# A change to a kernel

A Trainium2 kernel in Tile for eight cores. Each change is traced through the code before it is run; then its result is given, and at the end why.

## The reference

~~~python
import math
import jax, jax.numpy as jnp
from jax import lax
import numpy as np
D_MODEL = 1024
BATCH = 1
SEQ = 1024
DEPTH = 1
RET_WIDTH = D_MODEL
RET_HEADS = 8
RET_HEAD_DIM = RET_WIDTH // RET_HEADS
RET_CHUNK = 128
ROPE_BASE = 10000.0
LRU_WIDTH = D_MODEL
LRU_BLOCKS = 8
LRU_BLOCK_DIM = LRU_WIDTH // LRU_BLOCKS
LRU_C = 8.0
CONV_WIDTH = 4
MIX_WIDTH = RET_WIDTH + LRU_WIDTH
IN_SPLITS = (RET_WIDTH, 2 * RET_WIDTH, 3 * RET_WIDTH, 4 * RET_WIDTH, 4 * RET_WIDTH + LRU_WIDTH)
IN_WIDTH = 4 * RET_WIDTH + 2 * LRU_WIDTH
NORM_EPS = 1e-6
kernel_name = "hybrid_retention_rglru_parallel_heads"
def rms_norm(x, g):
    x32 = x.astype(jnp.float32)
    y = x32 * lax.rsqrt(jnp.mean(x32 * x32, axis=-1, keepdims=True) + NORM_EPS)
    return (y * g.astype(jnp.float32)).astype(x.dtype)
def rotary(x):
    T, d = x.shape[1], x.shape[-1]
    inv_freq = ROPE_BASE ** (-jnp.arange(0, d, 2, dtype=jnp.float32) / d)
    ang = jnp.arange(T, dtype=jnp.float32)[:, None] * inv_freq[None, :]
    cos = jnp.cos(ang)[None, :, None, :]
    sin = jnp.sin(ang)[None, :, None, :]
    x1, x2 = x[..., : d // 2], x[..., d // 2:]
    return jnp.concatenate([x1 * cos - x2 * sin, x1 * sin + x2 * cos], axis=-1)
def chunkwise_retention(q, k, v):
    B, T, H, d = q.shape
    C = RET_CHUNK
    nc = T // C
    log_g = jnp.log1p(-jnp.exp2(-5.0 - jnp.arange(H, dtype=jnp.float32)))
    idx = jnp.arange(C, dtype=jnp.float32)
    rel = idx[:, None] - idx[None, :]
    decay_mat = jnp.where(rel[None] >= 0,
                          jnp.exp(jnp.maximum(rel, 0.0)[None] * log_g[:, None, None]), 0.0)
    zeta = jnp.exp((C - 1 - idx)[None, :] * log_g[:, None])
    xi = jnp.exp((idx + 1)[None, :] * log_g[:, None])
    chunk_decay = jnp.exp(C * log_g)
    qc = q.reshape(B, nc, C, H, d)
    kc = k.reshape(B, nc, C, H, d)
    vc = v.reshape(B, nc, C, H, d)
    scores = jnp.einsum('bnqhd,bnkhd->bnhqk', qc, kc) * decay_mat[None, None]
    intra = jnp.einsum('bnhqk,bnkhe->bnqhe', scores, vc)
    kv = jnp.einsum('bnkhd,hk,bnkhe->nbhde', kc, zeta, vc)
    def step(state, kv_n):
        new_state = chunk_decay[None, :, None, None] * state + kv_n
        return new_state, state
    _, prev_states = lax.scan(step, jnp.zeros((B, H, d, d), jnp.float32), kv)
    prev_states = jnp.moveaxis(prev_states, 0, 1)
    cross = jnp.einsum('bnqhd,bnhde->bnqhe', qc, prev_states) * xi.T[None, None, :, :, None]
    return (intra + cross).reshape(B, T, H, d)
def group_norm_heads(o):
    mu = jnp.mean(o, axis=-1, keepdims=True)
    var = jnp.mean(jnp.square(o - mu), axis=-1, keepdims=True)
    return (o - mu) * lax.rsqrt(var + NORM_EPS)
def causal_depthwise_conv(x, w, b):
    T = x.shape[1]
    xp = jnp.pad(x, ((0, 0), (CONV_WIDTH - 1, 0), (0, 0)))
    out = b[None, None, :]
    for j in range(CONV_WIDTH):
        out = out + xp[:, j:j + T, :] * w[j][None, None, :]
    return out
def block_diag_linear(x, w, b):
    B, T, _ = x.shape
    xb = x.reshape(B, T, LRU_BLOCKS, LRU_BLOCK_DIM)
    y = jnp.einsum('btni,nio->btno', xb, w) + b[None, None]
    return y.reshape(B, T, LRU_WIDTH)
def rg_lru(x, gate_a_w, gate_a_b, gate_x_w, gate_x_b, lru_lambda):
    r = jax.nn.sigmoid(block_diag_linear(x, gate_a_w, gate_a_b))
    i = jax.nn.sigmoid(block_diag_linear(x, gate_x_w, gate_x_b))
    log_a = -LRU_C * r * jax.nn.softplus(-lru_lambda)[None, None, :]
    a = jnp.exp(log_a)
    mult = jnp.sqrt(jnp.maximum(1.0 - jnp.exp(2.0 * log_a), 0.0))
    b = mult * (i * x)
    def combine(left, right):
        a_l, b_l = left
        a_r, b_r = right
        return a_l * a_r, a_r * b_l + b_r
    _, h = lax.associative_scan(combine, (a, b), axis=1)
    return h
def setup_float32(seed: int = 0) -> dict:
    key = jax.random.key(0)
    ks = jax.random.split(key, 14)
    f32 = jnp.float32
    x = jax.random.normal(ks[0], (BATCH, SEQ, D_MODEL), f32)
    norm_in_g = 1.0 + 0.05 * jax.random.normal(ks[1], (D_MODEL,), f32)
    w_in = jax.random.normal(ks[2], (D_MODEL, IN_WIDTH), f32) * D_MODEL ** -0.5
    conv_w = jax.random.normal(ks[3], (CONV_WIDTH, LRU_WIDTH), f32) * CONV_WIDTH ** -0.5
    conv_b = 0.01 * jax.random.normal(ks[4], (LRU_WIDTH,), f32)
    gate_a_w = jax.random.normal(ks[5], (LRU_BLOCKS, LRU_BLOCK_DIM, LRU_BLOCK_DIM), f32) * LRU_BLOCK_DIM ** -0.5
    gate_a_b = 0.01 * jax.random.normal(ks[6], (LRU_BLOCKS, LRU_BLOCK_DIM), f32)
    gate_x_w = jax.random.normal(ks[7], (LRU_BLOCKS, LRU_BLOCK_DIM, LRU_BLOCK_DIM), f32) * LRU_BLOCK_DIM ** -0.5
    gate_x_b = 0.01 * jax.random.normal(ks[8], (LRU_BLOCKS, LRU_BLOCK_DIM), f32)
    a_c = jax.random.uniform(ks[9], (LRU_WIDTH,), f32, minval=0.9, maxval=0.999)
    a0 = a_c ** (1.0 / LRU_C)
    lru_lambda = jnp.log(a0) - jnp.log1p(-a0)
    w_out = jax.random.normal(ks[10], (MIX_WIDTH, D_MODEL), f32) * MIX_WIDTH ** -0.5
    norm_out_g = 1.0 + 0.05 * jax.random.normal(ks[11], (D_MODEL,), f32)
    return {"x": x, "norm_in_g": norm_in_g, "w_in": w_in, "conv_w": conv_w, "conv_b": conv_b,
            "gate_a_w": gate_a_w, "gate_a_b": gate_a_b, "gate_x_w": gate_x_w, "gate_x_b": gate_x_b,
            "lru_lambda": lru_lambda, "w_out": w_out, "norm_out_g": norm_out_g}
def reference_float32(x, norm_in_g, w_in, conv_w, conv_b, gate_a_w, gate_a_b, gate_x_w, gate_x_b,
              lru_lambda, w_out, norm_out_g):
    B, T, _ = x.shape
    f32 = jnp.float32
    h = x
    for _layer in range(DEPTH):
        xn = rms_norm(h, norm_in_g)
        proj = jnp.einsum('btd,de->bte', xn, w_in).astype(f32)
        q, k, v, g_ret, x_lru, g_lru = jnp.split(proj, IN_SPLITS, axis=-1)
        q = rotary(q.reshape(B, T, RET_HEADS, RET_HEAD_DIM))
        k = rotary(k.reshape(B, T, RET_HEADS, RET_HEAD_DIM)) * RET_HEAD_DIM ** -0.5
        v = v.reshape(B, T, RET_HEADS, RET_HEAD_DIM)
        o_ret = group_norm_heads(chunkwise_retention(q, k, v)).reshape(B, T, RET_WIDTH)
        y_ret = o_ret * jax.nn.silu(g_ret)
        xc = causal_depthwise_conv(x_lru, conv_w.astype(f32), conv_b.astype(f32))
        o_lru = rg_lru(xc, gate_a_w.astype(f32), gate_a_b.astype(f32), gate_x_w.astype(f32),
                       gate_x_b.astype(f32), lru_lambda.astype(f32))
        y_lru = o_lru * jax.nn.silu(g_lru)
        mixed = jnp.concatenate([y_ret, y_lru], axis=-1).astype(x.dtype)
        h = h + jnp.einsum('bte,ed->btd', mixed, w_out)
    return rms_norm(h, norm_out_g)
_drawn_inputs = setup_float32
def setup_float32(seed=0):
    import zlib
    import numpy as np
    out = dict(_drawn_inputs(seed))
    spreads = {}
    factors = {'conv_b': 2.954, 'gate_a_b': 64.0, 'gate_x_b': 64.0}
    for name, (base, spread) in spreads.items():
        noise = np.random.default_rng([zlib.crc32(name.encode()), seed]).standard_normal(out[name].shape)
        drawn = base * np.exp(spread * noise) if base else spread * noise
        out[name] = __import__('jax').numpy.asarray(drawn.astype(out[name].dtype))
    for name, factor in factors.items():
        out[name] = (out[name] * factor).astype(out[name].dtype)
    return out
def setup_inputs():
    return {k: jnp.asarray(v).astype(jnp.bfloat16) for k, v in setup_float32(0).items()}
def reference(**inputs):
    out = reference_float32(**{k: v.astype(jnp.float32) for k, v in inputs.items()})
    return jax.tree.map(lambda v: v.astype(jnp.bfloat16), out)
~~~

## The kernel

This version passes the check below. Parts that the changes do not touch are left out, as marked.

~~~python
import numpy as np
import ml_dtypes
import concourse.bass as bass
import concourse.tile as tile
from concourse import mybir
F32 = mybir.dt.float32
BF = mybir.dt.bfloat16
ALU = mybir.AluOpType
ACT = mybir.ActivationFunctionType
ALL = ("core_a", "core_b", "hbm")
T = 1024
D = 1024
C = 128
P = 256
PIECES = [(0, 256), (256, 256), (512, 256), (768, 128), (896, 128)]
NP = len(PIECES)
NT = P // C
NB = T // P
M0 = P // 8
EPS = 1e-6
STRIDE = 9.0
# ... lines 22 to 28 stand in the diff
class Op:
# ... lines 30 to 36 stand in the diff
            users[d].append(o)
    path = {}
    def down(o):
        if o.name not in path:
            path[o.name] = o.lead + o.dur + o.tail + LAT + max([down(u) for u in users[o.name]], default=0.0)
        return path[o.name]
    rank = {o.name: bias[o.p] - down(o) + RANK.get(o.name, 0.0) for o in ops}
    slot_time = {k: [0.0] * v for k, v in slots.items()}
    engine = {e: start for e in "PADGM"}
    wait = {o.name: len(o.deps) for o in ops}
    when = {o.name: o.lead for o in ops}
    ready = [o for o in ops if not o.deps]
    out, pe_ops = [], []
    while ready:
        best = None
        for o in ready:
            t = when[o.name]
            if o.alloc:
                free = slot_time[o.alloc.split(":")[0]]
# ... lines 56 to 62 left out
        _, o, t = best
        ready.remove(o)
        if o.alloc:
            free = slot_time[o.alloc.split(":")[0]]
# ... lines 67 to 81 left out
        if o.fn is not None:
            out.append((t, len(out), o.fn))
    if warm is not None:
        pe_ops.sort()
        for (t0, d), (t1, _) in zip(pe_ops, pe_ops[1:]):
            a, b = max(t0 + d, warm[1]()), t1 - 0.15
            if b - a > 0.3:
                out.append((a, len(out), lambda k=int((b - a) / 0.21): warm[0](k)))
    out.sort(key=lambda e: e[:2])
    return [e[2] for e in out]
def input_shard_spec():
    return {
        "conv_w": (None, ALL),
        "conv_b": (ALL,),
        "gate_a_w": (ALL, None, None),
        "gate_a_b": (ALL, None),
# ... lines 98 to 105 stand in the diff
    inv = 10000.0 ** (-np.arange(0, C, 2, dtype=np.float64) / C)
    ang = np.arange(T, dtype=np.float64)[None, :] * inv[:, None]
    cos = np.concatenate([np.cos(ang), np.cos(ang)], 0)
    sin = np.concatenate([np.sin(ang), -np.sin(ang)], 0)
# ... lines 110 to 112 left out
    i = np.arange(P)
    scale = C ** -0.5
    dec = np.zeros((8, C, NT * (NT + 1) // 2 * C + P))
# ... lines 116 to 132 left out
def kernel(tc, ins, outs):
# ... lines 134 to 139 left out
    NSC = dec_np.shape[2] - P
    with (
        tc.sbuf_pool(name="const", bufs=1) as cp,
        tc.sbuf_pool(name="work", bufs=2) as wp,
        tc.psum_pool(name="ps", bufs=1) as pp,
    ):
        x_sb = cp.tile([C, 2, D], BF, name="x_sb")
        xo = cp.tile([(NB - 1) * M0, D], BF, name="xo")
        wg = cp.tile([C, 8, 6, C], BF, name="wg")
# ... lines 149 to 164 stand in the diff
        gin = cp.tile([C, 8], BF, name="gin")
        nb = cp.tile([C, 2], F32, name="nb")
        sp = cp.tile([C, 2], F32, name="sp")
# ... lines 168 to 179 stand in the diff
        xv = x[0].rearrange("(t p) d -> p t d", p=C)
        wv = ins["w_in"].rearrange("(k p) (s c) -> p k s c", p=C, s=6)
        S = [dict() for _ in PIECES]
        G = {}
        def row(name):
# ... lines 185 to 197 stand in the diff
            nc.scalar.dma_start(out=x_sb[:, 0, :], in_=xv[:, 0, :])
            nc.scalar.dma_start(out=x_sb[:, 1, :], in_=xv[:, 1, :])
            nc.scalar.dma_start(out=prow[:], in_=ins["norm_in_g"].rearrange("(k p) -> k p", p=C))
            nc.scalar.preload_act_table_set("natural_log_exp_and_others")
            nc.sync.dma_start(
                out=xo[:],
                in_=x[0].rearrange("(q r i) d -> q r i d", q=NB, r=8)[1:, bass.ds(pid, 1), :, :])
            load_w(4)
            nc.sync.dma_start(out=prow2[0:4, :], in_=ins["conv_w"][:, :])
            load_w(0)
            nc.sync.dma_start(out=prow2[7:8, :], in_=row("lru_lambda"))
            load_w(1)
# ... lines 210 to 219 stand in the diff
                                    fill=0.0, base=0, channel_multiplier=1)
            nc.gpsimd.dma_start(out=prow2[4:5, :], in_=row("conv_b"))
            nc.gpsimd.dma_start(out=prow2[5:6, :], in_=ins["gate_a_b"][:, :])
            nc.gpsimd.dma_start(out=prow2[6:7, :], in_=ins["gate_x_b"][:, :])
            nc.vector.memset(wide[:], 0.0)
            nc.vector.memset(ones[:], 1.0 / C)
            nc.vector.memset(eps[:], EPS)
            nc.vector.memset(one[:], 1.0)
            nc.vector.memset(xl[:, 0:3], 0.0)
            pw = pp.tile([C, 512], F32, name="ph", bufs=1)
            def warm(k):
# ... lines 231 to 237 stand in the diff
            HD = D // 2
            def rstd(i, n=C, bias=eps):
                nc.scalar.activation(rs[i][:n], ss[i][:n], ACT.Ln, bias=bias[:n], scale=1.0 / D)
                nc.scalar.activation(rs[i][:n], rs[i][:n], ACT.Exp, scale=-0.5)
            def tr(i, n=C, tag="pj", bufs=3):
                pt = [pp.tile([C, 8, C], BF, name=tag, bufs=bufs), None]
                pt[1] = pt[0] if i == 2 else pp.tile([C, 8, C], BF, name="pgt", bufs=2)
                for k in range(8):
                    nc.tensor.transpose(pt[k // KD][:, k, :n], xs[i][:n, k * C:(k + 1) * C], ident[:n, :n])
                return pt
            def evac(i, pt):
                nc.vector.tensor_tensor(xn0[0][:, :, i * C:(i + 1) * C], pt[0][:, 0:KD, :],
                                        gin[:, 0:KD].unsqueeze(2).broadcast_to([C, KD, C]), op=ALU.mult)
# ... lines 251 to 273 stand in the diff
        def proj(p, s, dst):
            t0, n = PIECES[p]
            b, o = t0 // P, t0 % P
            for k in range(8):
# ... lines 278 to 285 stand in the diff
        def piece(cc, p):
            t0, n = PIECES[p]
            nt = n // C
            tsl = slice(t0, t0 + n)
            H = C // 2
            Q = S[p]
            def ps(name, shape, bufs):
                return pp.tile(shape, F32, name=name, bufs=bufs)
            def sb(name, shape, dt=F32):
                Q[name] = wp.tile(shape, dt, name=name)
                return Q[name]
            def xl_proj():
                Q["px"] = ps("pj", [C, n], 3)
                if p == 0:
                    for t in range(nt):
# ... lines 301 to 306 left out
            def xl_evac():
                nc.scalar.activation(xl[:, 3 + t0:3 + t0 + n], Q["px"][:], ACT.Copy)
            def qk_proj():
                Q["pq"] = ps("pj", [C, 2, n], 3)
                proj(p, 0, Q["pq"][:, 0, :])
            def k_proj():
                proj(p, 1, Q["pq"][:, 1, :])
            def qk_evac():
                nc.scalar.activation(sb("qk", [C, 2, n], BF)[:], Q["pq"][:], ACT.Copy)
            def conv():
                cv = sb("cv", [C, n])
                nc.vector.tensor_scalar(cv[:], xl[:, t0:t0 + n], pf[:, 8:9], pf[:, 12:13], op0=ALU.mult, op1=ALU.add)
                sb("xc", [C, n], BF)
                for j in range(1, 4):
                    dst = cv if j < 3 else Q["xc"]
# ... lines 322 to 331 stand in the diff
                    nc.tensor.matmul(Q["pg"][:, i, :], lhsT=gw[:, i, :], rhs=Q["xc"][:], start=True, stop=True)
            def eg_exp():
                sb("eg", [C, 2, n])
                for i in range(2):
                    nc.scalar.activation(Q["eg"][:, i, :], Q["pg"][:, i, :], ACT.Exp, bias=nb[:, i:i + 1], scale=-1.0)
            def rope_a():
                rb, qk = sb("rb", [C, 2, n], BF), Q["qk"]
                nc.vector.tensor_tensor(rb[:H], qk[H:], rope[H:, 1:2, tsl].broadcast_to([H, 2, n]), op=ALU.mult)
                nc.vector.tensor_tensor(rb[H:], qk[:H], rope[:H, 1:2, tsl].broadcast_to([H, 2, n]), op=ALU.mult)
            def rope_b():
                eng = nc.gpsimd if POOL_ROPE[p] else nc.vector
                eng.tensor_tensor(sb("ra", [C, 2, n], BF)[:], Q["qk"][:], rope[:, 0:1, tsl].broadcast_to([C, 2, n]), op=ALU.mult)
            def rope_c():
                nc.vector.tensor_tensor(Q["ra"][:], Q["ra"][:], Q["rb"][:], op=ALU.add)
            def qx():
                if p > 0:
                    nc.gpsimd.tensor_tensor(sb("qx", [C, n], BF)[:], Q["ra"][:, 0, :], dec[:, NSC:NSC + n], op=ALU.mult)
            def eg_clamp():
                clamp(Q["eg"][:])
# ... lines 351 to 363 stand in the diff
                for j in range(nt):
                    w = n - j * C
                    nc.tensor.matmul(Q["psc"][:, off:off + w], lhsT=Q["ra"][:, 1, j * C:(j + 1) * C],
                                     rhs=Q["ra"][:, 0, j * C:n], start=True, stop=True)
                    off += w
                Q["off"] = off
            def kT():
                if p < NP - 1:
                    Q["pk"] = pp.tile([C, 8, C], BF, name="ps", bufs=1)
                    for j in range(nt):
                        nc.tensor.transpose(Q["pk"][:, j, :], Q["ra"][:, 1, j * C:(j + 1) * C], ident[:])
            def decay():
                nc.vector.tensor_tensor(sb("sc", [C, Q["off"]], BF)[:], Q["psc"][:], dec[:, 0:Q["off"]], op=ALU.mult)
            def kz():
                if p < NP - 1:
# ... lines 379 to 384 left out
            def o_mm():
                Q["po"] = ps("po", [C, 2, n], 1)
                po = Q["po"]
                if p > 0:
                    nc.tensor.matmul(po[:, 0, :], lhsT=S[p - 1]["sb"][:], rhs=Q["qx"][:], start=True, stop=False)
# ... lines 390 to 411 left out
                    nc.vector.tensor_copy(sb("sb", [C, C], BF)[:], state[:])
# ... lines 413 to 431 left out
            def scan():
# ... lines 433 to 435 left out
                nc.vector.tensor_tensor_scan(sb("h", [C, n])[:], Q["a"][:], Q["m"][:], init, op0=ALU.mult, op1=ALU.add)
            def o_sq():
                nc.scalar.activation(sb("o2", [C, n], BF)[:], Q["po"][:, 0, :], ACT.Square)
            def var_mm():
                nc.tensor.matmul(Q["po"][:, 1, :], lhsT=ones[:], rhs=Q["o2"][:], start=True, stop=True)
            def var_ln():
                nc.scalar.activation(sb("lv", [C, n])[:], Q["po"][:, 1, :], ACT.Ln, bias=eps[:])
            def tg_exp():
                nc.scalar.activation(sb("tg", [C, 2, n])[:], Q["pgt"][:], ACT.Exp, scale=-1.0)
            def tg_clamp():
                clamp(Q["tg"][:])
            def tg_ln():
                nc.scalar.activation(Q["tg"][:], Q["tg"][:], ACT.Ln)
            def gl_exp():
                nc.scalar.activation(Q["tg"][:, 1, :], Q["tg"][:, 1, :], ACT.Exp, scale=-1.0)
# ... lines 451 to 458 stand in the diff
                nc.scalar.activation(Q["lv"][:], Q["lv"][:], ACT.Exp, scale=-1.0)
# ... lines 460 to 465 stand in the diff
            def act(w, bias=0):
                return 0.09 + w / 1200 + 0.094 * bias
            def dve(w, rate=1.0):
                return 0.08 + w / (960 * rate)
            def mm(cols):
                return 0.000512 * cols
            pj = 8 * mm(n)
            xr = "xn%d" % (t0 // P)
            offw = nt * (nt + 1) // 2 * C
            last = p == NP - 1
            prev = p - 1
            L = []
            def op(fn, eng, dur, deps, alloc=None, free=(), extra=()):
                L.append(Op(f"{fn.__name__}.{p}", eng, dur, [f"{d}.{p}" for d in deps] + list(extra), fn, p,
                            alloc, free))
# ... lines 481 to 486 left out
            op(gates, "P", 2 * mm(n), ["conv"], "pj:pg")
            op(eg_exp, "A", 2 * act(n, 1), ["gates"], free=["pj:pg"])
            op(eg_clamp, "D", dve(2 * n, 2), ["eg_exp"])
            op(eg_ln, "A", act(2 * n), ["eg_clamp"])
            op(r_exp, "A", act(n), ["eg_ln"])
            op(a_exp, "A", act(n, 1), ["r_exp"], extra=["par2"])
            op(m_sq, "G", 0.1 + n / 440, ["a_exp"])
            op(m_one, "D", dve(n, 2), ["m_sq"])
            op(m_ln, "A", act(n), ["m_one"])
            op(m_mix, "D", dve(n), ["m_ln"])
            op(m_exp2, "A", act(n), ["m_mix"])
            op(u_mul, "G", 0.1 + n / 440, ["m_exp2"])
            op(scan, "D", dve(2 * n), ["u_mul", "a_exp"], extra=[f"scan.{prev}"] if p else [])
            op(rope_a, "D", 2 * dve(2 * n, 2), ["qk_evac"], extra=["rope0"])
# ... lines 501 to 510 stand in the diff
            op(gl_proj, "P", pj, ["gr_proj"], extra=[xr, "w5"])
            op(tg_exp, "A", act(2 * n), ["gl_proj"])
            op(tg_clamp, "D", dve(2 * n, 2), ["tg_exp"])
            op(tg_ln, "A", act(2 * n), ["tg_clamp"])
            op(gl_exp, "A", act(n), ["tg_ln"])
            op(gl_mul, "D", dve(n), ["gl_exp"])
            op(y_lru, "G", 0.1 + n / 440, ["gl_mul", "scan"])
            op(o_mm, "P", mm(offw + n), ["v_evac", "decay", "qx"], "po:po", extra=[f"st_cast.{prev}"] if p else [])
            if not last:
                op(kT, "P", mm(n), ["rope_c"], "ps:pk")
                op(kz, "D", nt * 0.19, ["kT"], free=["ps:pk"])
                op(kv_mm, "P", mm(n), ["kz", "v_evac"], "ps:pkv")
                op(kv_upd, "D", 0.26, ["kv_mm"], free=["ps:pkv"], extra=[f"st_cast.{prev}"] if p else [])
                op(st_cast, "D", 0.14, ["kv_upd"])
            op(o_sq, "A", act(n), ["o_mm"])
            op(var_mm, "P", mm(n), ["o_sq"])
            op(var_ln, "A", act(n, 1), ["var_mm"])
            op(e_mix, "D", dve(n), ["var_ln", "tg_ln"])
# ... lines 529 to 543 stand in the diff
                    Q["left"] = [len(YW[p])] * nt
                first = Q["left"][t] == len(YW[p])
# ... lines 546 to 569 stand in the diff
                nc.scalar.activation(Q["st"][:], Q["st"][:], ACT.Ln, bias=eps[:], scale=1.0 / D)
# ... lines 571 to 577 stand in the diff
                        Q["st"][:, t:t + 1], None, op0=ALU.mult)
                nc.sync.dma_start(out=out[0, t0:t0 + n, :].rearrange("(t p) c -> p t c", p=C), in_=ot[:])
# ... lines 580 to 593 stand in the diff
                Op(f"fsum.{p}", "D", 0.09, [f"hx.{p}"], fsum, p),
                Op(f"frs.{p}", "A", 0.45, [f"fsum.{p}"], frs, p),
                Op(f"fmul.{p}", "D", 0.4 * nt, [f"frs.{p}"], fmul, p),
                Op(f"outx.{p}", "M", 1.56 * f, [f"fmul.{p}"], None, p, lead=1.0, tail=1.0),
            ]
            return L
        def setup(cc, H):
            def own_a():
                nc.scalar.activation(H["xs"][2][:H["no"]], xo[:], ACT.Square, accum_out=H["ss"][2][:H["no"]])
                H["rstd"](2, H["no"])
            def own_b():
                nc.vector.tensor_scalar(H["xs"][2][:H["no"]], xo[:], H["rs"][2][:H["no"]], None, op0=ALU.mult)
            def own_c():
                G["pt2"] = H["tr"](2, H["no"])[0]
            def own_d():
                for b in range(1, NB):
                    nc.vector.tensor_tensor(xns[b][:], G["pt2"][:, :, (b - 1) * M0:b * M0],
                                            gin[:].unsqueeze(2).broadcast_to([C, 8, M0]), op=ALU.mult)
            def own_e():
                exchange(cc, xnb[1], xns[1], cc.sems[1])
                nc.gpsimd.dma_start(out=rope[:, :, P:T], in_=rope_d[:, :, P:T])
# ... lines 615 to 629 stand in the diff
                nc.scalar.activation(sp[:, 0:1], pf[:, 15:16], ACT.Abs)
                nc.scalar.activation(sp[:, 0:1], sp[:, 0:1], ACT.Exp, scale=-1.0)
                nc.scalar.activation(sp[:, 0:1], sp[:, 0:1], ACT.Ln, bias=one[:])
            def par_d():
                nc.vector.tensor_tensor(csp[:], sp[:, 0:1], sp[:, 1:2], op=ALU.add)
                nc.vector.tensor_scalar(csp[:], csp[:], -8.0, None, op0=ALU.mult)
# ... lines 636 to 642 stand in the diff
                Op("own_c", "P", 0.45, ["own_b"], own_c, 0, "pj:pt2"),
                Op("own_d", "D", 1.02, ["own_c"], own_d, 0, None, ["pj:pt2"]),
                Op("own_e", "G", 3.0, ["own_d"], own_e, 0),
                ev("dma0", 13.4),
# ... lines 647 to 653 stand in the diff
                Op("wo", "-", 0.0, ["wox"], None, 0),
                Op("par_a", "P", 0.05, ["p2"], par_a, 0, "ps:pp2"),
                Op("par_b", "D", 0.45, ["par_a"], par_b, 0, None, ["ps:pp2"]),
                Op("par", "-", 0.0, ["par_b"], None, 0),
                Op("par_c", "A", 0.7, ["par_b"], par_c, 0),
                Op("par_d", "D", 0.5, ["par_c"], par_d, 0),
                Op("par2", "-", 0.0, ["par_d"], None, 0),
            ]
        with tc.collective(replica_groups=[list(range(8))], sems=NB + 2 * NP + 1,
                           shared_outs=[t[:] for t in xnb[1:] + sum(yall, []) + hall]) as cc, tc.manual_schedule():
            H = head()
            ops = setup(cc, H)
            for p in range(NP):
                ops += piece(cc, p) + outp(cc, p)
# ... lines 668 to 670 left out
            bias = {}
# ... lines 672 to 675 left out
            tail = {}
            def warm(k):
                if "pw" not in tail:
                    tail["pw"] = pp.tile([C, 2, P], F32, name="pgt", bufs=2)
                for _ in range(k):
                    nc.tensor.matmul(tail["pw"][:, 0, :], lhsT=ones[:], rhs=wide[:, 0:P], start=True, stop=True)
            times = {}
            for fn in schedule(ops, bias, {"pj": 3, "ps": 1, "po": 1, "pgt": 2, "ph": 1},
                               warm=(warm, lambda: times[f"y_ret2.{NP - 2}"] + 0.5), times=times):
                fn()
~~~

## The check

Each version is built for the chip and then run in the instruction-level simulator with its race detector on. The run must end, and the outputs must be finite and agree with the reference within bounds. A version can fail by a data race, a semaphore race, a deadlock, NaN or inf, wrong values, a read of memory that it has not written, or a refusal by the build. The simulator fills memory that was never written with NaN and refuses most reads of bytes that still belong to an earlier tile. Tile gives a tile its slot at its first write; tiles of one tag take their slots in the order in which the code first writes them, while other ready work may be reordered; a deadlock over slots is found when the kernel is built.

## Change 1, to the kernel above

~~~diff
--- before.py
+++ after.py
@@ -22,7 +22,9 @@
 POOL_ROPE = [True, True, True, False, False]
 RANK = {}
 EARLY = [False] * NP
+SPLIT = [n == P for _, n in PIECES]
 YW = [(2,)] * (NP - 1) + [(1, 1)]
+START = 6.9
 LAT = 0.13
 ALPHA = 0.0
 KD = 5
@@ -30,7 +32,7 @@
     def __init__(self, name, eng, dur, deps, fn, p, alloc=None, free=(), lead=0.0, tail=0.0):
         self.name, self.eng, self.dur, self.deps, self.fn, self.p = name, eng, dur, deps, fn, p
         self.alloc, self.free, self.lead, self.tail = alloc, list(free), lead, tail
-def schedule(ops, bias, slots, start=7.5, warm=None, times=None):
+def schedule(ops, bias, slots, start=START, warm=None, times=None):
     users = {o.name: [] for o in ops}
     for o in ops:
         for d in o.deps:
@@ -98,8 +100,8 @@
         "gate_x_w": (ALL, None, None),
         "gate_x_b": (ALL, None),
         "lru_lambda": (ALL,),
-        "w_out": (None, ALL),
-        "norm_out_g": (ALL,),
+        "w_out": (None, ("core_b", "hbm")),
+        "norm_out_g": (("core_b", "hbm"),),
     }
 def _tables():
     half = C // 2
@@ -149,16 +151,20 @@
         rope = cp.tile([C, 2, T], BF, name="rope")
         dec = cp.tile([C, NSC + P], BF, name="dec")
         vec = cp.tile([C, NT + 2], F32, name="vec")
-        wo = cp.tile([C, 16, C], BF, name="wo")
+        wo = cp.tile([C, 16, 2 * C], BF, name="wo")
+        wo2 = cp.tile([C, 16, C], BF, name="wo2")
         gw = cp.tile([C, 2, C], BF, name="gw")
-        xres = cp.tile([C, 8, C], BF, name="xres")
-        gout = cp.tile([C, C], BF, name="gout")
+        xres = cp.tile([C, sum(SPLIT), 2 * C], BF, name="xres")
+        xres2 = cp.tile([C, NP - sum(SPLIT), C], BF, name="xres2")
+        gout = cp.tile([C, 2 * C], BF, name="gout")
+        gout2 = cp.tile([C, C], BF, name="gout2")
+        wvc = cp.tile([C, 8, C], BF, name="wvc")
+        wvm = cp.tile([C, 8], F32, name="wvm")
         prow = cp.tile([8, C], BF, name="prow")
         prow2 = cp.tile([8, C], BF, name="prow2")
         ident = cp.tile([C, C], BF, name="ident")
         ones = cp.tile([C, C], BF, name="ones")
         wide = cp.tile([C, 512], BF, name="wide")
-        cmat = cp.tile([C, C], BF, name="cmat")
         eps = cp.tile([C, 1], F32, name="eps")
         one = cp.tile([C, 1], F32, name="one")
         pf = cp.tile([C, 16], F32, name="pf")
@@ -168,12 +174,13 @@
         csp = cp.tile([C, 1], F32, name="csp")
         state = cp.tile([C, C], F32, name="state")
         xl = cp.tile([C, 3 + T], BF, name="xl")
-        ysend = [[cp.tile([C, w * n], BF, name=f"ysend{p}_{i}") for i, w in enumerate(YW[p])]
-                 for p, (_, n) in enumerate(PIECES)]
-        yall = [[cp.tile([C, 8, w * n], BF, name=f"yall{p}_{i}") for i, w in enumerate(YW[p])]
+        ysend = [[cp.tile([C, 8, 2, n // 2] if SPLIT[p] else [C, w * n], BF, name=f"ysend{p}_{i}")
+                  for i, w in enumerate(YW[p])] for p, (_, n) in enumerate(PIECES)]
+        yall = [[cp.tile([C, 8, n if SPLIT[p] else w * n], BF, name=f"yall{p}_{i}") for i, w in enumerate(YW[p])]
                 for p, (_, n) in enumerate(PIECES)]
-        hsend = [cp.tile([C, n // 2 + n // C], F32, name=f"hsend{p}") for p, (_, n) in enumerate(PIECES)]
-        hall = [cp.tile([C, 8, n // 2 + n // C], F32, name=f"hall{p}") for p, (_, n) in enumerate(PIECES)]
+        HS = [1 if SPLIT[p] else n // C for p, (_, n) in enumerate(PIECES)]
+        hsend = [cp.tile([C, n // 2 + HS[p]], F32, name=f"hsend{p}") for p, (_, n) in enumerate(PIECES)]
+        hall = [cp.tile([C, 8, n // 2 + HS[p]], F32, name=f"hall{p}") for p, (_, n) in enumerate(PIECES)]
         xn0 = [cp.tile([C, w, P], BF, name=f"xn0{i}") for i, w in enumerate((KD, 8 - KD))]
         xns = [None] + [cp.tile([C, 8, M0], BF, name=f"xns{b}") for b in range(1, NB)]
         xnb = [None] + [cp.tile([C, 8, 8, M0], BF, name=f"xnb{b}") for b in range(1, NB)]
@@ -185,13 +192,20 @@
             return ins[name].rearrange("(o c) -> o c", o=1)
         pid = nc.sync.partition_id()
         pid_g = nc.gpsimd.partition_id()
+        pid_v = nc.vector.partition_id()
         def load_w(s):
             nc.sync.dma_start(out=wg[:, :, s, :], in_=wv[:, :, s, bass.ds(pid * C, C)])
         def exchange(cc, dst, src, sem):
             d, f = dst[:], src[:]
+            if len(f.shape) == 4:
+                inc = cc.remote_dma_broadcast_einops(d, f.rearrange("p s i f -> p s (i f)"), remote_sem=sem,
+                                                     rearrange="R p S f -> S p R f")
+                cc.wait_inc(sem, inc, acquire=[dst[:]])
+                return
             if len(f.shape) == 3:
-                d = d.rearrange("p r k i -> p r (k i)")
-                f = f.rearrange("p k i -> p (k i)")
+                inc = cc.remote_dma_broadcast_einops(d, f, remote_sem=sem, repeat="R p k i -> S p k R i")
+                cc.wait_inc(sem, inc, acquire=[dst[:]])
+                return
             inc = cc.remote_dma_broadcast_einops(d, f, remote_sem=sem, repeat="R p f -> S p R f")
             cc.wait_inc(sem, inc, acquire=[dst[:]])
         def head():
@@ -210,10 +224,10 @@
             nc.sync.dma_start(out=gw[:, 0, :], in_=ins["gate_a_w"][0])
             nc.sync.dma_start(out=gw[:, 1, :], in_=ins["gate_x_w"][0])
             nc.sync.dma_start(out=rope[:, :, 0:P], in_=rope_d[:, :, 0:P])
-            load_w(2)
+            load_w(3)
             nc.sync.dma_start(out=dec[:], in_=dec_d[bass.ds(pid, 1), :, :].rearrange("o p f -> p (o f)"))
             nc.sync.dma_start(out=vec[:], in_=vec_d[bass.ds(pid, 1), :, :].rearrange("o p f -> p (o f)"))
-            load_w(3)
+            load_w(2)
             load_w(5)
             nc.gpsimd.memset(ident[:], 1.0)
             nc.gpsimd.affine_select(ident[:], ident[:], pattern=[[-1, C]], compare_op=ALU.is_equal,
@@ -231,7 +245,7 @@
                 for _ in range(k):
                     nc.tensor.matmul(pw[:], lhsT=ones[:], rhs=wide[:], start=True, stop=True)
             warm(9)
-            ss = [cp.tile([C, 1], F32, name=f"ss{i}") for i in range(4)]
+            ss = [cp.tile([C, 1], F32, name=f"ss{i}") for i in range(6)]
             rs = [cp.tile([C, 1], F32, name=f"rs{i}") for i in range(3)]
             xs = [cp.tile([C, D], BF, name=f"xs{i}") for i in range(3)]
             no = (NB - 1) * M0
@@ -251,23 +265,25 @@
                 for k in range(KD, 8):
                     nc.scalar.activation(xn0[1][:, k - KD, i * C:(i + 1) * C], pt[1][:, k, :], ACT.Copy,
                                          scale=pf[:, k:k + 1])
-            nc.scalar.activation(xs[0][:], x_sb[:, 0, :], ACT.Square, accum_out=ss[0][:])
-            rstd(0)
+            def sumsq(i, src, j, n=C):
+                nc.vector.scalar_tensor_tensor(xs[i][:n, HD:], src[:, HD:], 1.0, src[:, HD:],
+                                               op0=ALU.mult, op1=ALU.mult, accum_out=ss[j][:n])
+                nc.vector.tensor_scalar(ss[j][:n], ss[j][:n], 1.0 / D, EPS, op0=ALU.mult, op1=ALU.add)
+                nc.scalar.activation(xs[i][:n, :HD], src[:, :HD], ACT.Square, accum_out=ss[i][:n])
+            sumsq(0, x_sb[:, 0, :], 4)
+            rstd(0, bias=ss[4])
             ppar = pp.tile([C, 8], BF, name="ps", bufs=1)
             nc.tensor.transpose(ppar[:], prow[:], ident[:8, :8])
-            nc.vector.scalar_tensor_tensor(xs[1][:, HD:], x_sb[:, 1, HD:], 1.0, x_sb[:, 1, HD:],
-                                           op0=ALU.mult, op1=ALU.mult, accum_out=ss[3][:])
-            nc.vector.tensor_scalar(ss[3][:], ss[3][:], 1.0 / D, EPS, op0=ALU.mult, op1=ALU.add)
-            nc.scalar.activation(xs[1][:, :HD], x_sb[:, 1, :HD], ACT.Square, accum_out=ss[1][:])
+            sumsq(1, x_sb[:, 1, :], 3)
             nc.vector.tensor_scalar(xs[0][:], x_sb[:, 0, :], rs[0][:], None, op0=ALU.mult)
             nc.vector.tensor_copy(pf[:, 0:8], ppar[:])
             nc.vector.tensor_copy(gin[:], pf[:, 0:8])
             rstd(1, bias=ss[3])
             pt0 = tr(0)
-            warm(2)
+            warm(1)
             nc.vector.tensor_scalar(xs[1][:], x_sb[:, 1, :], rs[1][:], None, op0=ALU.mult)
             pt1 = tr(1)
-            warm(3)
+            warm(1)
             evac(0, pt0)
             evac(1, pt1)
             return dict(rstd=rstd, tr=tr, xs=xs, ss=ss, rs=rs, no=no)
@@ -278,8 +294,7 @@
                 if b == 0:
                     rhs, d = xn0[k // KD][:, k % KD, o:o + n], dst
                 else:
-                    rhs = xnb[b][:, o // M0:(o + n) // M0, k, :]
-                    d = dst.rearrange("c (r i) -> c r i", i=M0)
+                    rhs, d = xnb[b][:, k, :, :].rearrange("c r i -> c (r i)")[:, o:o + n], dst
                 nc.tensor.matmul(d, lhsT=wg[:, k, s, :], rhs=rhs, start=(k == 0), stop=(k == 7))
         def clamp(e):
             nc.vector.tensor_scalar(e, e, 2.0 ** 60, 1.0, op0=ALU.min, op1=ALU.add)
@@ -322,10 +337,15 @@
                     nc.vector.scalar_tensor_tensor(dst[:], xl[:, t0 + j:t0 + j + n], pf[:, 8 + j:9 + j], cv[:],
                                                    op0=ALU.mult, op1=ALU.add)
             def v_proj():
-                Q["pv"] = ps("pj", [C, 2, n], 3)
-                proj(p, 2, Q["pv"][:, 0, :])
-            def vf_evac():
-                nc.scalar.activation(sb("vf", [C, n], BF)[:], Q["pv"][:, 0, :], ACT.Copy)
+                Q["pv"] = ps("pj", [C, nt, C], 3)
+                b, o = t0 // P, t0 % P
+                for t in range(nt):
+                    for k in range(8):
+                        if b == 0:
+                            lhsT = xn0[k // KD][:, k % KD, o + t * C:o + (t + 1) * C]
+                        else:
+                            lhsT = xnb[b][:, k, :, :].rearrange("c r i -> c (r i)")[:, o + t * C:o + (t + 1) * C]
+                        nc.tensor.matmul(Q["pv"][:, t, :], lhsT=lhsT, rhs=wvc[:, k, :], start=(k == 0), stop=(k == 7))
             def gates():
                 Q["pg"] = ps("pj", [C, 2, n], 3)
                 for i in range(2):
@@ -351,13 +371,8 @@
             def gr_proj():
                 Q["pgt"] = ps("pgt", [C, 2, n], 2)
                 proj(p, 3, Q["pgt"][:, 0, :])
-            def v_center():
-                for t in range(nt):
-                    nc.tensor.matmul(Q["pv"][:, 1, t * C:(t + 1) * C], lhsT=Q["vf"][:, t * C:(t + 1) * C],
-                                     rhs=cmat[:], start=True, stop=True)
             def v_evac():
-                sb("v", [C, nt, C], BF)
-                nc.vector.tensor_copy(Q["v"][:].rearrange("c t e -> c (t e)"), Q["pv"][:, 1, :])
+                nc.scalar.activation(sb("v", [C, nt, C], BF)[:], Q["pv"][:], ACT.Copy)
             def scores():
                 Q["psc"] = ps("ps", [C, nt * (nt + 1) // 2 * C], 1)
                 off = 0
@@ -451,8 +466,21 @@
             def gl_mul():
                 nc.vector.tensor_tensor(Q["tg"][:, 1, :], Q["pgt"][:, 1, :], Q["tg"][:, 1, :], op=ALU.mult)
             def y_lru():
+                if SPLIT[p]:
+                    nc.gpsimd.tensor_tensor(ysend[p][0][:, 0:5:4, 1, :], half(Q["h"][:]), half(Q["tg"][:, 1, :]),
+                                            op=ALU.mult)
+                    return
                 dst = ysend[p][-1]
                 nc.gpsimd.tensor_tensor(dst[:, dst.shape[1] - n:], Q["h"][:], Q["tg"][:, 1, :], op=ALU.mult)
+            def half(ap):
+                return ap.rearrange("c (g i) -> c g i", g=2)
+            def dup(i):
+                v = ysend[p][0][:].rearrange("c (g s) i f -> c g s i f", g=2)
+                nc.vector.tensor_copy(v[:, :, 1:4, i, :], v[:, :, 0:1, i, :].broadcast_to([C, 2, 3, n // 2]))
+            def dup_l():
+                dup(1)
+            def dup_r():
+                dup(0)
             def e_mix():
                 nc.vector.scalar_tensor_tensor(Q["lv"][:], Q["lv"][:], 0.5, Q["tg"][:, 0, :], op0=ALU.mult, op1=ALU.add)
             def e_exp():
@@ -460,6 +488,10 @@
             def y_ret():
                 nc.vector.tensor_tensor(Q["lv"][:], Q["pgt"][:, 0, :], Q["lv"][:], op=ALU.mult)
             def y_ret2():
+                if SPLIT[p]:
+                    nc.vector.tensor_tensor(ysend[p][0][:, 0:5:4, 0, :], half(Q["po"][:, 0, :]), half(Q["lv"][:]),
+                                            op=ALU.mult)
+                    return
                 nc.vector.tensor_tensor(ysend[p][0][:, 0:n], Q["po"][:, 0, :], Q["lv"][:], op=ALU.mult)
             def send(i):
                 exchange(cc, yall[p][i], ysend[p][i], cc.sems[NB + 2 * NP if i else NB + p])
@@ -501,10 +533,8 @@
             op(rope_b, *(("G", 0.1 + n / 220) if POOL_ROPE[p] else ("D", dve(2 * n, 2))), ["qk_evac"])
             op(rope_c, "D", 0.1 + dve(2 * n, 2), ["rope_a", "rope_b"])
             op(qx, "G", 0.1 + n / 480 if p else 0.0, ["rope_c"])
-            op(v_proj, "P", pj, [], "pj:pv", extra=[xr, "w2"])
-            op(vf_evac, "A", act(n), ["v_proj"])
-            op(v_center, "P", mm(n), ["vf_evac"], extra=["par"])
-            op(v_evac, "D", dve(n), ["v_center"], free=["pj:pv"])
+            op(v_proj, "P", pj, [], "pj:pv", extra=[xr, "wvc"])
+            op(v_evac, "A", act(n), ["v_proj"], free=["pj:pv"])
             op(scores, "P", mm(offw), ["rope_c"], "ps:psc")
             op(decay, "D", dve(offw), ["scores"], free=["ps:psc"])
             op(gr_proj, "P", pj, [], "pgt:pgt", extra=[xr, "w3"])
@@ -529,15 +559,27 @@
             op(e_exp, "A", act(n), ["e_mix"])
             op(y_ret, "D", dve(n), ["e_exp"])
             op(y_ret2, "D", dve(n), ["y_ret"], free=["po:po", "pgt:pgt"], extra=[f"gl_mul.{p}"])
+            if SPLIT[p]:
+                op(dup_l, "D", 0.33, ["y_lru"])
+                op(dup_r, "D", 0.33, ["y_ret2"])
             for i, w in enumerate(YW[p]):
-                src = [["y_ret2", "y_lru"]] if len(YW[p]) == 1 else [["y_ret2"], ["y_lru"]]
+                src = [["dup_r", "dup_l"] if SPLIT[p] else ["y_ret2", "y_lru"]] if len(YW[p]) == 1 else [["y_ret2"], ["y_lru"]]
                 L.append(Op(f"send{i}.{p}", "G", 0.1, [f"{k}.{p}" for k in src[i]], lambda i=i: send(i), p))
-                L.append(Op(f"yx{i}.{p}", "M", 1.46 * w * n / P, [f"send{i}.{p}"], None, p, lead=0.5, tail=0.35))
+                L.append(Op(f"yx{i}.{p}", "M", 1.46 * (1 if SPLIT[p] else w) * n / P, [f"send{i}.{p}"], None, p, lead=0.5, tail=0.35))
             return L
         def outp(cc, p):
             t0, n = PIECES[p]
             nt = n // C
             Q = S[p]
+            npc = sum(SPLIT[:p]) if SPLIT[p] else p - sum(SPLIT[:p])
+            def mm2(j):
+                if "ph" not in Q:
+                    Q["ph"] = pp.tile([C, 2 * C], F32, name="ph", bufs=1)
+                    nc.tensor.matmul(Q["ph"][:], lhsT=ident[:], rhs=xres[:, npc, :], start=True, stop=False)
+                for k in range(4 * j, 4 * j + 4):
+                    for i in range(2):
+                        nc.tensor.matmul(Q["ph"][:], lhsT=yall[p][0][:, k, i * C:(i + 1) * C], rhs=wo[:, 8 * i + k, :],
+                                         start=False, stop=(k == 7 and i == 1))
             def mm(t, i):
                 if "ph" not in Q:
                     Q["ph"] = pp.tile([C, nt, C], F32, name="ph", bufs=1)
@@ -546,24 +588,35 @@
                 Q["left"][t] -= 1
                 dst = Q["ph"][:, t, :]
                 if first:
-                    nc.tensor.matmul(dst, lhsT=ident[:], rhs=xres[:, t0 // C + t, :], start=True, stop=False)
+                    nc.tensor.matmul(dst, lhsT=ident[:], rhs=xres2[:, npc, :], start=True, stop=False)
                 w = YW[p][i]
                 for k in range(8 * w):
                     o = (k // 8) * n + t * C
-                    nc.tensor.matmul(dst, lhsT=yall[p][i][:, k % 8, o:o + C], rhs=wo[:, 8 * i + k, :],
+                    nc.tensor.matmul(dst, lhsT=yall[p][i][:, k % 8, o:o + C], rhs=wo2[:, 8 * i + k, :],
                                      start=False, stop=(Q["left"][t] == 0 and k == 8 * w - 1))
             def hsq():
+                if SPLIT[p]:
+                    jk = wp.tile([C, 2 * C], F32, name="jk2")
+                    nc.scalar.activation(jk[:], Q["ph"][:], ACT.Square, accum_out=hsend[p][:, n // 2:n // 2 + 1])
+                    return
                 for t in range(nt):
                     jk = wp.tile([C, C], F32, name="jk")
                     nc.scalar.activation(jk[:], Q["ph"][:, t, :], ACT.Square,
                                          accum_out=hsend[p][:, n // 2 + t:n // 2 + t + 1])
             def hg():
+                if SPLIT[p]:
+                    nc.vector.tensor_tensor(hsend[p][:, 0:n // 2].bitcast(BF), Q["ph"][:], gout[:], op=ALU.mult)
+                    return
                 hb16 = hsend[p][:, 0:n // 2].bitcast(BF).rearrange("p (t c) -> p t c", t=nt)
-                nc.vector.tensor_tensor(hb16, Q["ph"][:], gout[:].unsqueeze(1).broadcast_to([C, nt, C]), op=ALU.mult)
+                nc.vector.tensor_tensor(hb16, Q["ph"][:], gout2[:].unsqueeze(1).broadcast_to([C, nt, C]), op=ALU.mult)
             def hsend_x():
                 exchange(cc, hall[p], hsend[p], cc.sems[NB + NP + p])
             def fsum():
                 Q["st"] = wp.tile([C, nt], F32, name="st")
+                if SPLIT[p]:
+                    nc.vector.tensor_reduce(Q["st"][:], hall[p][:, :, n // 2:].rearrange("p (g c) t -> p g (c t)", g=2),
+                                            axis=mybir.AxisListType.X, op=ALU.add)
+                    return
                 nc.vector.tensor_reduce(Q["st"][:], hall[p][:, :, n // 2:].rearrange("p r t -> p t r"),
                                         axis=mybir.AxisListType.X, op=ALU.add)
             def frs():
@@ -571,7 +624,11 @@
                 nc.scalar.activation(Q["st"][:], Q["st"][:], ACT.Exp, scale=-0.5)
             def fmul():
                 ot = wp.tile([C, nt, D], BF, name="ot")
-                for t in range(nt):
+                for g in range(2 if SPLIT[p] else 0):
+                    nc.vector.tensor_scalar(ot[:, g, :].rearrange("p (r c) -> p r c", r=4),
+                                            hall[p][:, 4 * g:4 * g + 4, 0:n // 2].bitcast(BF),
+                                            Q["st"][:, g:g + 1], None, op0=ALU.mult)
+                for t in range(0 if SPLIT[p] else nt):
                     nc.vector.tensor_scalar(
                         ot[:, t, :].rearrange("p (r c) -> p r c", r=8),
                         hall[p][:, :, t * C // 2:(t + 1) * C // 2].bitcast(BF),
@@ -580,14 +637,18 @@
             f = n / P
             L = []
             done = []
-            for t in range(nt):
+            for j in range(2 if SPLIT[p] else 0):
+                L.append(Op(f"om0{j}.{p}", "P", 1.07, ["om00." + str(p)] if j else [f"yx0.{p}", "wo"],
+                            lambda j=j: mm2(j), p, None if j else "ph:ph"))
+                done = [f"om0{j}.{p}"]
+            for t in range(0 if SPLIT[p] else nt):
                 for i, w in enumerate(YW[p]):
                     al = "ph:ph" if t == 0 and i == 0 else None
-                    dep = [f"yx{i}.{p}", "wo"] + ([f"om00.{p}"] if not al else [])
+                    dep = [f"yx{i}.{p}", "wo2"] + ([f"om00.{p}"] if not al else [])
                     L.append(Op(f"om{t}{i}.{p}", "P", 0.56 * w, dep, lambda t=t, i=i: mm(t, i), p, al))
                     done.append(f"om{t}{i}.{p}")
             L += [
-                Op(f"hsq.{p}", "A", 0.3 * nt, done, hsq, p),
+                Op(f"hsq.{p}", "A", 0.4 if SPLIT[p] else 0.3 * nt, done, hsq, p),
                 Op(f"hg.{p}", "D", 0.08 + n / 960, [f"hsq.{p}"] if EARLY[p] else done, hg, p, None, ["ph:ph"]),
                 Op(f"hsx.{p}", "G", 0.1, [f"hsq.{p}", f"hg.{p}"], hsend_x, p),
                 Op(f"hx.{p}", "M", 1.48 * f, [f"hsx.{p}"], None, p, lead=0.5, tail=0.3),
@@ -615,15 +676,28 @@
                 exchange(cc, xnb[2], xns[2], cc.sems[2])
                 nc.gpsimd.dma_start(out=wo[:], in_=ins["w_out"].rearrange("(k p) c -> p k c", p=C))
                 exchange(cc, xnb[3], xns[3], cc.sems[3])
-                nc.gpsimd.dma_start(out=xres[:], in_=xv[:, :, bass.ds(pid_g * C, C)])
-                nc.gpsimd.dma_start(out=gout[:], in_=row("norm_out_g").broadcast_to([C, C]))
+                nc.gpsimd.dma_start(out=gout[:], in_=row("norm_out_g").broadcast_to([C, 2 * C]))
+                c, g = pid_g % 4, pid_g // 4
+                xq = x[0].rearrange("(q p) d -> p q d", p=C)
+                for i in range(sum(SPLIT)):
+                    nc.gpsimd.dma_start(out=xres[:, i, :],
+                                        in_=xq[:, bass.ds(g + 2 * i, 1), bass.ds(c * (2 * C), 2 * C)])
+                nc.gpsimd.dma_start(out=xres2[:], in_=xq[:, 2 * sum(SPLIT):, bass.ds(c * (2 * C) + g * C, C)])
+            def wo_half():
+                nc.vector.tensor_copy(wo2[:], wo[:, :, bass.ds((pid_v // 4) * C, C)])
+            def gout_half():
+                nc.vector.tensor_copy(gout2[:], gout[:, bass.ds((pid_v // 4) * C, C)])
+            def wv_mean():
+                nc.vector.tensor_reduce(wvm[:], wg[:, :, 2, :], axis=mybir.AxisListType.X, op=ALU.add)
+            def wv_sub():
+                nc.vector.scalar_tensor_tensor(wvc[:], wvm[:].unsqueeze(2).broadcast_to([C, 8, C]), -1.0 / C,
+                                               wg[:, :, 2, :], op0=ALU.mult, op1=ALU.add)
             def par_a():
                 ppar2 = pp.tile([C, 8], BF, name="ps", bufs=1)
                 nc.tensor.transpose(ppar2[:], prow2[:], ident[:8, :8])
                 G["pp2"] = ppar2
             def par_b():
                 nc.vector.tensor_copy(pf[:, 8:16], G["pp2"][:])
-                nc.vector.tensor_scalar(cmat[:], ident[:], 1.0 / C, None, op0=ALU.subtract)
                 nc.vector.tensor_scalar(nb[:], pf[:, 13:15], -1.0, None, op0=ALU.mult)
                 nc.vector.tensor_scalar(sp[:, 1:2], pf[:, 15:16], -1.0, 0.0, op0=ALU.mult, op1=ALU.max)
             def par_c():
@@ -636,7 +710,7 @@
             def ev(name, t):
                 return Op(name, "-", 0.0, [], None, 0, lead=t)
             return [
-                ev("xn0", 7.45), ev("h2", 7.75), ev("w4", 6.0), ev("w0", 7.5), ev("w1", 8.9), ev("w2", 11.1), ev("w3", 13.1),
+                ev("xn0", 6.95), ev("h2", 7.35), ev("w4", 6.0), ev("w0", 7.5), ev("w1", 8.9), ev("w3", 11.1), ev("w2", 13.1),
                 ev("w5", 14.5), ev("rope0", 9.6), ev("p2", 7.7),
                 Op("own_a", "A", 1.45, ["h2"], own_a, 0),
                 Op("own_b", "D", 0.4, ["own_a"], own_b, 0),
@@ -647,7 +721,13 @@
                 Op("xn1x", "M", 1.46, ["own_d", "dma0"], None, 0, lead=0.5, tail=0.35),
                 Op("xn2x", "M", 2.62, ["xn1x"], None, 0, tail=0.35),
                 Op("xn3x", "M", 4.4, ["xn2x"], None, 0, tail=0.35),
-                Op("wox", "M", 1.64, ["xn3x"], None, 0, tail=1.0),
+                Op("wox", "M", 4.4, ["xn3x"], None, 0, tail=1.0),
+                Op("wo_half", "D", 0.65, ["wox"], wo_half, 2),
+                Op("gout_half", "D", 0.12, ["wo_half"], gout_half, 2),
+                Op("wo2", "-", 0.0, ["gout_half"], None, 2),
+                Op("wv_mean", "D", 1.15, ["w2"], wv_mean, 0),
+                Op("wv_sub", "D", 1.15, ["wv_mean"], wv_sub, 0),
+                Op("wvc", "-", 0.0, ["wv_sub"], None, 0),
                 Op("xn1", "-", 0.0, ["xn1x"], None, 0),
                 Op("xn2", "-", 0.0, ["xn2x"], None, 0),
                 Op("xn3", "-", 0.0, ["xn3x"], None, 0),
~~~

### Trace

1. Hunks, in diff order.
 - Constants: `SPLIT` is true for pieces 0, 1, 2 (n = 256) and false for 3, 4 (n = 128); `START` is 6.9.
 - Shard spec: `w_out` and `norm_out_g` go over ("core_b", "hbm"), so 256 columns per core.
 - Tiles: `wo` [C,16,256], new `wo2`, `xres` [C,3,256], `xres2` [C,2,128], `gout`, `gout2`, `wvc`, `wvm`; `cmat` is dropped; `ysend`, `yall`, `hsend`, `hall` are reshaped for split pieces.
 - `exchange`: a 4-D branch with `rearrange`, and a 3-D branch into a k-major `xnb`. `load_w(2)` and `load_w(3)` swap.
 - Head: `sumsq`, six `ss` tiles, fewer warm matmuls.
 - `proj` reads the k-major `xnb`; `v_proj` yields token-major centred v in tag pj; `vf_evac` and `v_center` go.
 - `y_lru`, `y_ret2`, `dup_l`, `dup_r` fill eight destination slots.
 - `outp`: `mm2`, `hsq`, `hg`, `fsum`, `fmul` get split forms; `mm` uses `xres2` and `wo2`.
 - Setup: loads of `xres`, `xres2`, `gout`; copies `wo_half`, `gout_half`; `wv_mean`, `wv_sub`; event times.

2. Head. Does `rstd(0, bias=ss[4])` still give the mean square plus eps? VectorE puts the sum of squares of columns 512..1023 in `ss[4]`, then applies `1.0 / D, EPS`. ScalarE sums columns 0..511 into `ss[0]`, and Ln takes ss[0]/D + ss[4]. The sum is complete. `own_a` still squares all of `xo` and uses the default `eps`. Indices 3 and 4 lie inside the six tiles.

3. Normalised input exchange. The destination is `xnb[b]` [C, k=8, r=8, 32], and `repeat="R p k i -> S p k R i"` puts sender R at r = R. `xo` takes row group r = pid, so token r*32 + i of block b is at (k, r, i). `rearrange("c r i -> c (r i)")` is contiguous: 8*32 = 256. Piece 3 has t0 = 768, b = 3, o = 0 and reads 0:128; piece 4 has o = 128 and reads 128:256. Both are in bounds and in token order.

4. Centred v. `wv_mean` sums `wg[:, :, 2, :]` over its 128 columns into F32 `wvm` [C,8]. `wv_sub` gives wg - wvm/128 in `wvc`. Subtracting the column mean from the weights makes each token's v row mean zero, which is what `cmat` did. `v_proj` depends on "wvc", which depends on `w2`; the `wg` bytes come from `load_w(2)`. For piece 0, t = 0 uses xn0 columns 0:128 and t = 1 uses 128:256, each with K in eight steps. Does the start of t = 1 damage t = 0 in the shared bank? The Trainium skill's PSUM page says that the first matmul flag clears bits and not data; group 0 has finished its eight steps, so its data stay. `v_evac` copies [C, nt, C] and frees `pj:pv`. No reader of `cmat` is left among the changed lines that removed it.

5. Split send. `ysend[p][0]` is [C, 8, 2, 128]. `y_lru` writes slots 0 and 4 (`0:5:4`), index 1, from the two token halves; `y_ret2` writes the same slots at index 0. `dup` views s as (2, 4) and copies slot 0 to 1..3 and slot 4 to 5..7. All 8*2*128 elements have a writer, and the send depends on `dup_r` and `dup_l`. GpSimd reads only `h` and `tg` from SBUF, so no PSUM operand reaches it. With `R p S f -> S p R f`, destinations 0..3 get tokens 0:128 of the piece and 4..7 get 128:256.

6. Split output, p = 0. `mm2(0)` starts `ph` [C,256] with ident times `xres[:, 0, :]`, then k = 0..3 for i = 0, 1; `mm2(1)` runs k = 4..7 and stops at k = 7, i = 1. The weights `wo[:, 8*i + k, :]` match retention rows 0..7 and LRU rows 8..15. The residual uses tile `g + 2 * i` and columns `c * (2 * C)`, with c = pid % 4 and g = pid // 4. For pid 5: c = 1, g = 1, tile 1, columns 256:512. That is consistent with the destination halves of step 5.

7. Split norm. `hsend` is 128 + 1 F32 words; 128 words hold 256 bf16 values. `fsum` groups senders as (g, c), four partial sums per half, giving [C,2]. Is merging c (stride 129) with a t of size 1 legal? t is one element wide, so the merged axis still has one step of 129. `fmul` places senders 4g..4g+3 at column blocks of 256 with token tile g. Sender 4g + c holds columns c*256, so the placement is right.

8. Unsplit pieces, p = 3 and 4. `wo_half` copies `wo[:, :, bass.ds((pid_v // 4) * C, C)]` into `wo2`; `gout_half` does likewise. Core pid therefore computes output columns c*256 + g*128. `xres2` says the same: `bass.ds(c * (2 * C) + g * C, C)`. `npc` is 0 for piece 3 and 1 for piece 4, and `xq[:, 6:, ...]` supplies tiles 6 and 7. Every operand inside one core agrees.

9. Where do those columns land? `hsend_x` sends through the 2-D branch `R p f -> S p R f`, so sender r lies at `hall[p][:, r]`. `fmul` for t = 0 keeps `ot[:, t, :].rearrange("p (r c) -> p r c", r=8)` against `hall[p][:, :, ...]`. Sender r is written at column r*128.
 - r = 0: holds 0, written at 0, correct.
 - r = 1: holds 256:384, written at 128:256.
 - r = 2: holds 512, written at 256.
 - r = 3: holds 768, written at 384.
 - r = 4: holds 128, written at 512.
 - r = 5: holds 384, written at 640.
 - r = 6: holds 640, written at 768.
 - r = 7: holds 896, written at 896, correct.
 Before the change, core r owned columns r*128 (`bass.ds(pid_g * C, C)` with shards over ALL), and the same line was right.

10. Does anything later undo the permutation? The store is `out[0, t0:t0 + n, :].rearrange("(t p) c -> p t c", p=C)` from `ot`, with columns straight. Could the rank order differ from pid? Steps 5 to 7 need rank = pid with g major, and the passing kernel's r*128 placement needs rank = pid too. The residual alone, added at c*256 + g*128, shows which columns a core holds. The question ends in a fault: tokens 768..1023 have six of their eight column blocks exchanged.

11. Remaining places. `st` for unsplit pieces sums over all eight senders, which permutation does not alter, so the values stay finite. Slots: `ph` is at most one bank, `pgt` is unchanged, and `v_proj` allocates one pj slot as before. `wo2` and `gout2` are written before "wo2" releases `om`. The SBUF total cannot be formed from the printed lines; the larger `wo`, new `wo2` and larger `ysend` are partly offset by `yall`, which falls from 8192 to 4096 bytes for each of three pieces. DMA into `xres[:, i, :]` from a source with a unit middle axis resembles the `xo` load. How the builder handles the `rearrange` argument and `pid_g % 4` is not shown, and the Trainium skill does not say.

12. Weighing. No ordering, slot or operand fault was found. The column permutation of pieces 3 and 4 is certain on every schedule, touches a quarter of the tokens, and swaps unrelated order-one outputs. The forecast is finite wrong values, with a small remainder for a build refusal on unseen builder behaviour.

Verdict before the run: it gives wrong values (chance of passing: 4 in 100).

### Result

The version gave wrong values.

~~~text
AssertionError: relative error 6.129117e-01 > 2e-2
assert 0.6129116892607468 < 0.02
~~~

## Trying a fix

Step 9 found this fault. Exchanging six of eight uncorrelated blocks for a quarter of the tokens predicts a relative error near sqrt(2 * 0.25 * 0.75) = 0.612; the message gives 0.6129116892607468 against 0.02. `fmul` must place sender r at (r % 4) * 256 + (r // 4) * 128.

~~~diff
--- before.py
+++ after.py
@@ -630,8 +630,9 @@
                                             Q["st"][:, g:g + 1], None, op0=ALU.mult)
                 for t in range(0 if SPLIT[p] else nt):
-                    nc.vector.tensor_scalar(
-                        ot[:, t, :].rearrange("p (r c) -> p r c", r=8),
-                        hall[p][:, :, t * C // 2:(t + 1) * C // 2].bitcast(BF),
-                        Q["st"][:, t:t + 1], None, op0=ALU.mult)
+                    for g in range(2):
+                        nc.vector.tensor_scalar(
+                            ot[:, t, :].rearrange("p (c g i) -> p g c i", c=4, g=2)[:, g, :, :],
+                            hall[p][:, 4 * g:4 * g + 4, t * C // 2:(t + 1) * C // 2].bitcast(BF),
+                            Q["st"][:, t:t + 1], None, op0=ALU.mult)
                 nc.sync.dma_start(out=out[0, t0:t0 + n, :].rearrange("(t p) c -> p t c", p=C), in_=ot[:])
             f = n / P
~~~

For each g, senders 4g..4g+3 now reach columns c * 256 + g * 128, where `wo2`, `gout2` and `xres2` put them. Both loops together write all 1024 columns of `ot`. No tile, semaphore or space total changes, and each operand keeps two free dimensions, as in the split branch. The permutation alone accounts for nearly the whole error, so a hidden second fault is unlikely. Chance of passing: 94 in 100.

The patched version passed the check.

The pass confirms that the placement of pieces 3 and 4 was the fault and that no second one hid behind it in the simulator; the patched version was not run on a chip. The patch cures the fault and keeps every part of the change. It gives up only the single `tensor_scalar` per token tile, now two over `g`. The ownership itself cannot be mended in `wo2`, `gout2` and `xres2` alone: under the new shard spec core r holds the 256 columns of `w_out` from (r % 4) * 256 on, and these contain the block at r*128 only for r = 0 and r = 7.

## Why change 1 failed

A gathered block must be stored at the columns that its sender owns. The rule is index arithmetic in the code: `hall[p][:, r]` carries the sender's rank and nothing about its columns. Before the change every core owned columns r*128, so rank order and column order were one. A chip would compute the same wrong output.

The trace in hindsight. Steps 8 and 9 decided it and hold: step 8 derived the owned columns, and step 9's eight rows recount correctly. The passing run settles, for the simulator, step 11's doubts about space, the `rearrange` exchange and `pid_g % 4`, and step 7's question about the merged (c, t) axis, since the patched version differs from the failing one only in the `fmul` placement. Step 10's rank = pid is borne out by the patch, which uses the same numbering.

To carry over. When a change gives cores a new column ownership for some pieces, write out rank against owned columns for each path and compare it with the place where the gathered blocks are stored, including paths whose store line the diff leaves alone.
